# A change to a kernel

A Trainium2 kernel in Tile. Each change is traced through the code before it is run; then its result is given, and at the end why.

## The inputs

From the reference program:

~~~python
D_MODEL = 1024
BATCH = 1
SEQ = 512
DEPTH = 1
N_MIXERS = 4
MIX_W = D_MODEL // N_MIXERS
HEAD_DIM = 64
N_Q_HEADS = MIX_W // HEAD_DIM
N_KV_HEADS = 2
Q_PER_KV = N_Q_HEADS // N_KV_HEADS
KV_W = N_KV_HEADS * HEAD_DIM
GMLP_GROUPS = 4
GMLP_CHUNK = 128
CMP_LEN = 32
CMP_STRIDE = 16
CMP_HIDDEN = 128
SEL_BLOCK = 64
SEL_TOPK = 8
N_LOCAL_BLOCKS = 2
WINDOW = 512
Q_BLOCK = 128
CONF_KERNEL = 31
SCONV_KERNEL = 3
D_FF = 4 * D_MODEL
NSA_GATE_W = N_Q_HEADS * 3
IN_WIDTHS = (MIX_W, MIX_W, MIX_W, KV_W, KV_W, KV_W, KV_W, KV_W, KV_W, NSA_GATE_W, MIX_W, MIX_W, MIX_W, MIX_W, MIX_W)
IN_COLS = sum(IN_WIDTHS)
NEG_INF = -1e30
kernel_name = "hybrid_gated_nsa_gmlp_conv_block"
_first_inputs = setup_inputs
_narrow_inputs = setup_inputs
~~~

The reference program's inputs, by name, type and shape:

~~~text
x: float32 [1, 512, 1024]
norm1_g: float32 [1, 1024]
w_in: float32 [1, 1024, 2828]
gmlp_ln_g: float32 [1, 256]
gmlp_ln_b: float32 [1, 256]
gmlp_ws: float32 [1, 4, 128, 128]
gmlp_bs: float32 [1, 4, 128]
nsa_q_norm_g: float32 [1, 64]
nsa_k_norm_g: float32 [1, 3, 64]
nsa_cmp_pe: float32 [1, 2, 32, 64]
nsa_cmp_w1: float32 [1, 2, 2048, 128]
nsa_cmp_w2: float32 [1, 2, 128, 64]
conf_conv_w: float32 [1, 31, 256]
conf_conv_b: float32 [1, 256]
conf_ln_g: float32 [1, 256]
conf_ln_b: float32 [1, 256]
sconv_w: float32 [1, 3, 256]
w_branch: float32 [1, 4, 256, 1024]
w_gate: float32 [1, 1024, 4096]
b_gate: float32 [1, 4096]
w_out: float32 [1, 1024, 1024]
norm2_g: float32 [1, 1024]
w_mlp1: float32 [1, 1024, 4096]
w_mlp2: float32 [1, 4096, 1024]
~~~

## The kernel

This version passes the check below.

~~~python
from contextlib import ExitStack
import concourse.bass as bass
import concourse.tile as tile
from concourse import mybir
from concourse.masks import make_identity
from concourse._compat import with_exitstack
F32 = mybir.dt.float32
F32R = mybir.dt.float32r
I32 = mybir.dt.int32
AF = mybir.ActivationFunctionType
ALU = mybir.AluOpType
AX = mybir.AxisListType
PSUM = bass.MemoryType.PSUM
P = 128
S = 512
D = 1024
NT = S // P
KT = D // P
MW = 256
HD = 64
DFF = 4096
NF = DFF // P
NCMP = 31
CT = 31
HPW = 268
C_GU, C_GV, C_Q, C_KC, C_KS, C_KW, C_NG = 0, 256, 512, 768, 1024, 1280, 1536
C_CA, C_CB, C_SB, C_SC, C_SH = 1548, 1804, 2060, 2316, 2572
O_BG, O_CW, O_CB, O_CG, O_CLB, O_SW, O_PE, N_SM = 0, 32, 94, 96, 98, 100, 106, 138
R_LNG, R_LNB, R_QG, R_KG, N_ROW = 0, 256, 512, 576, 768
@with_exitstack
def block_kernel(ctx: ExitStack, tc: tile.TileContext, x, w_in, w_branch, w_gate, w_out,
                 w_mlp1, w_mlp2, cmp_w1, cmp_w2, ws_t, bs, smalls, rows, norm1_g, norm2_g, out):
    nc = tc.nc
    const = ctx.enter_context(tc.tile_pool(name="const", bufs=1))
    wp = ctx.enter_context(tc.tile_pool(name="wp", bufs=3))
    psp = ctx.enter_context(tc.tile_pool(name="psp", bufs=4, space=PSUM))
    left = ctx.enter_context(ExitStack())
    big = left.enter_context(tc.tile_pool(name="big", bufs=1))
    right = ctx.enter_context(ExitStack())
    br = right.enter_context(tc.tile_pool(name="br", bufs=1, side="right"))
    att_stack = right.enter_context(ExitStack())
    att = att_stack.enter_context(tc.tile_pool(name="att", bufs=1, side="right"))
    ncopy = [0]
    def ps(name, dt=F32):
        return psp.tile([P, 512], dt, tag="ps", name=name)
    def ps2(name, dt=F32):
        return psp.tile([P, 2, 512], dt, tag="ps2", name=name, bufs=2)
    def t4(name, shape, dt=F32):
        return br.tile(shape, dt, tag="t4", name=name, bufs=8)
    def f32(ap):
        return ap.bitcast(F32)
    def evac(out_, in_):
        ncopy[0] += 1
        if ncopy[0] % 2:
            nc.scalar.copy(out_, in_)
        else:
            nc.vector.tensor_copy(out_, in_)
    def split(src, hi, lo):
        nc.scalar.copy(hi, src)
        nc.vector.tensor_tensor(out=lo, in0=src, in1=f32(hi), op=ALU.subtract)
    def mm3(dst, l, r, start, stop):
        nc.tensor.matmul(dst, l[0], r[0], start=start, stop=False)
        nc.tensor.matmul(dst, l[0], r[1], start=False, stop=False)
        nc.tensor.matmul(dst, l[1], r[0], start=False, stop=stop)
    pieces = []
    made = []
    def piece(name, srcs, nk, pool=None):
        n = sum(a.shape[1] for a in srcs)
        st = {}
        def load():
            if st:
                return
            raw = wp.tile([P, 4 * HPW], F32, tag="raw", name=f"raw_{name}", bufs=4)
            rv = raw[:, : nk * n].rearrange("p (k c) -> p k c", k=nk)
            o = 0
            for a in srcs:
                nc.sync.dma_start(rv[:, :, o : o + a.shape[1]], a.rearrange("(k p) c -> p k c", p=P))
                o += a.shape[1]
            st["raw"] = raw[:, : nk * n]
        def make():
            load()
            v = [(pool() if pool else wp).tile([P, 4 * HPW], F32R, tag=tag, name=f"{tag}_{name}")[:, : nk * n]
                 for tag in ("hi", "lo")]
            split(st["raw"], v[0], v[1])
            return [a.rearrange("p (k c) -> p k c", k=nk) for a in v]
        pieces.append((load, make))
    def get(i, ahead):
        while len(made) < min(i + 1 + ahead, len(pieces)):
            made.append(pieces[len(made)][1]())
        for j in range(len(made), min(len(made) + 2, len(pieces))):
            pieces[j][0]()
        return made[i]
    nxt = [0]
    def take(n=1, ahead=2):
        r = [get(nxt[0] + i, ahead) for i in range(n)]
        nxt[0] += n
        return r
    def win(name, cols, tok):
        if tok:
            for h in range(2):
                piece(f"{name}{h}", [w_in[h * 512 : (h + 1) * 512, c : c + m] for c, m in cols], 4)
        else:
            for j in range(2):
                piece(f"{name}{j}", [w_in[:, cols[0][0] + j * P : cols[0][0] + (j + 1) * P]], 8)
    wop = []
    win("q", [(C_Q, 256), (C_NG, 12)], True)
    win("kv0", [(C_KS, 256)], True)
    win("kv1", [(C_KW, 256)], True)
    win("kc", [(C_KC, 256)], False)
    win("gv", [(C_GV, 256)], True)
    win("gu", [(C_GU, 256)], False)
    def gate_pieces(n):
        for c in range(4):
            for j in range(2):
                c0 = n * D + c * 256 + j * P
                piece(f"wg{n}{c}{j}", [w_gate[:, c0 : c0 + P]], 8)
            piece(f"wb{n}{c}", [w_branch[n, :, c * 256 : (c + 1) * 256]], 2)
    gate_pieces(0)
    for nm, c in (("cb", C_CB), ("ca", C_CA), ("sh", C_SH), ("sC", C_SC), ("sB", C_SB)):
        win(nm, [(c, 256)], False)
    gate_pieces(3)
    gate_pieces(1)
    gate_pieces(2)
    for q in range(2):
        for k in range(4):
            piece(f"wo{q}{k}", [w_out[k * 256 : (k + 1) * 256, q * 512 : (q + 1) * 512]], 2, lambda: wop[0])
    NH = NF // 2
    for fh in range(2):
        for f in range(fh * NH, (fh + 1) * NH):
            piece(f"m1_{f}", [w_mlp1[:, f * P : (f + 1) * P]], 8)
        for q in range(2):
            for f0 in range(fh * NH, (fh + 1) * NH, 2):
                piece(f"m2_{q}{f0}", [w_mlp2[f0 * P : f0 * P + 256, q * 512 : (q + 1) * 512]], 2)
    tasks = []
    now = [0]
    class Task:
        def __init__(self, gen, deps=()):
            self.gen, self.deps, self.at, self.done = gen, list(deps), None, False
            tasks.append(self)
        def step(self):
            try:
                self.at = now[0] + (next(self.gen) or 0)
            except StopIteration:
                self.done = True
                tasks.remove(self)
        def ready(self):
            if self.at is None:
                return all(d.done for d in self.deps)
            return now[0] >= self.at
    def tick(most=2):
        now[0] += 1
        n = 0
        for t in list(tasks):
            if n < most and not t.done and t.ready():
                t.step()
                n += 1
    def finish(*ts):
        for t in ts:
            while not t.done:
                for d in t.deps:
                    finish(d)
                t.step()
    def rsqrt(dst, src, scale, eps, name):
        pr, n = src.shape[0], src.shape[1]
        h = const.tile([P, 16], F32, tag="rs_h", name=f"rsh_{name}", bufs=2)[:pr, :n]
        t = const.tile([P, 16], F32, tag="rs_t", name=f"rst_{name}", bufs=2)[:pr, :n]
        nc.vector.tensor_scalar(out=h, in0=src, scalar1=scale, scalar2=eps, op0=ALU.mult, op1=ALU.add)
        di = dst.bitcast(I32)
        nc.vector.tensor_scalar(out=di, in0=h.bitcast(I32), scalar1=1, scalar2=None, op0=ALU.arith_shift_right)
        nc.vector.tensor_scalar(out=di, in0=di, scalar1=-1.0, scalar2=float(0x5F3759DF), op0=ALU.mult, op1=ALU.add)
        nc.vector.tensor_scalar_mul(h, h, -0.5)
        for _ in range(3):
            nc.vector.tensor_tensor(out=t, in0=dst, in1=dst, op=ALU.mult)
            nc.vector.tensor_tensor(out=t, in0=t, in1=h, op=ALU.mult)
            nc.vector.scalar_tensor_tensor(out=dst, in0=t, scalar=1.5, in1=dst, op0=ALU.add, op1=ALU.mult)
    g1row = br.tile([1, D], F32, tag="yb0", name="g1row")
    nc.scalar.dma_start(g1row, norm1_g)
    xts = []
    for t in range(NT):
        xt = t4(f"x_{t}", [P, D])
        nc.sync.dma_start(xt, x[t * P : (t + 1) * P, :])
        xts.append(xt)
        if t < 2:
            pieces[t][0]()
    ident = const.tile([P, P], F32, name="ident")
    make_identity(nc, ident)
    sm = const.tile([P, N_SM], F32, name="sm")
    nc.gpsimd.dma_start(sm, smalls)
    row = const.tile([P, N_ROW], F32, name="row")
    nc.gpsimd.dma_start(row, rows.partition_broadcast(P))
    ones = const.tile([P, P], F32, name="ones")
    nc.vector.memset(ones, 1.0)
    identr = const.tile([P, P], F32R, name="identr")
    nc.vector.tensor_copy(identr, ident)
    onem = const.tile([P, P], F32, name="onem")
    nc.vector.memset(onem, 1.0 / MW)
    dmask = const.tile([P, P], F32, name="dmask")
    nc.gpsimd.memset(dmask, 3.0e38)
    nc.gpsimd.affine_select(out=dmask, in_=dmask, pattern=[[-1, P]], compare_op=ALU.is_ge,
                            fill=-1.0e30, base=0, channel_multiplier=1)
    cmask = const.tile([P, NT, 32], F32, name="cmask")
    nc.gpsimd.memset(cmask, 3.0e38)
    nc.gpsimd.affine_select(out=cmask, in_=cmask, pattern=[[P, NT], [-16, 32]], compare_op=ALU.is_ge,
                            fill=-1.0e30, base=-31, channel_multiplier=1)
    cval = const.tile([P, NT, 32], F32, name="cval")
    nc.gpsimd.memset(cval, 1.0)
    nc.gpsimd.affine_select(out=cval, in_=cval, pattern=[[P, NT], [-16, 32]], compare_op=ALU.is_ge,
                            fill=0.0, base=-31, channel_multiplier=1)
    VBD = att.tile([P, 4, HD], F32, name="VBD")
    nc.gpsimd.memset(VBD, 0.0)
    w2 = att.tile([P, 2, HD], F32, name="w2")
    nc.gpsimd.dma_start(w2, cmp_w2.rearrange("j e d -> e j d"))
    hb = const.tile([P, 32], F32, name="hb")
    cg = const.tile([P, 8], F32, name="cg")
    def scaled_consts():
        nc.vector.tensor_scalar_mul(hb, sm[:, O_BG : O_BG + 32], 0.5)
        nc.vector.tensor_scalar_mul(cg[:, 0:4], sm[:, O_CG : O_CG + 4], 0.5)
        nc.vector.tensor_scalar_mul(cg[:, 4:8], sm[:, O_CG : O_CG + 4], 0.25)
    XH = big.tile([P, KT, S], F32R, name="XH")
    XL = big.tile([P, KT, S], F32R, name="XL")
    def grow(rowt, name):
        g = ps2(f"g_{name}")
        for h in range(2):
            nc.tensor.matmul(g[:, h, :], ones[0:1, :], rowt[:, h * 512 : (h + 1) * 512], start=True, stop=True)
        return g
    def norm_scale(xt, xs, g, ss, t, name):
        r = const.tile([P, 1], F32, tag="nr", name=f"r_{name}{t}", bufs=2)
        rsqrt(r, ss, 1.0 / D, 1e-6, f"{name}{t}")
        for h in range(2):
            sl = slice(h * 512, (h + 1) * 512)
            nc.vector.scalar_tensor_tensor(out=xs[:, sl], in0=xt[:, sl], scalar=r[:, 0:1], in1=g[:, h, :],
                                           op0=ALU.mult, op1=ALU.mult)
    def norm_tr(xs, t, name, H, L):
        for h in range(2):
            pt = ps(f"tr_{name}{t}{h}")
            for j in range(4):
                k = 4 * h + j
                nc.tensor.transpose(pt[:, j * P : (j + 1) * P], xs[:, k * P : (k + 1) * P], ident)
            split(pt.rearrange("p (j c) -> p j c", j=4), H[:, 4 * h : 4 * h + 4, t * P : (t + 1) * P],
                  L[:, 4 * h : 4 * h + 4, t * P : (t + 1) * P])
    QT = [att.tile([P, 4, S], F32R, name=f"QT{i}") for i in range(2)]
    KTT = att.tile([P, 2, 2, S], F32R, name="KTT")
    KCT = att.tile([P, 64], F32R, name="KCT")
    V = att.tile([P, NT, 2, P], F32, name="V")
    TG = att.tile([P, NT, 12], F32, name="TG")
    COE = att.tile([P, 3, NT, 4], F32, name="COE")
    SUM = att.tile([P, 3, NT, 4], F32, name="SUM")
    PC = att.tile([P, NT, P], F32, name="PC")
    YB = [br.tile([P, 2, S], F32R, tag=f"yb{i}", name=f"YB{i}") for i in range(2)]
    def head_norm(acc_view, nh, gcol, sc, t, name):
        w = nh * HD
        raw = att.tile([P, 256], F32, tag="hraw", name=f"hraw_{name}{t}", bufs=2)
        nc.scalar.copy(raw[:, :w], acc_view)
        sq = att.tile([P, 256], F32, tag="hsq", name=f"hsq_{name}{t}", bufs=1)
        nc.vector.tensor_tensor(out=sq[:, :w], in0=raw[:, :w], in1=raw[:, :w], op=ALU.mult)
        ss = att.tile([P, 4], F32, tag="hss", name=f"hss_{name}{t}", bufs=2)
        nc.vector.tensor_reduce(out=ss[:, :nh], in_=sq[:, :w].rearrange("p (h d) -> p h d", d=HD), axis=AX.X, op=ALU.add)
        r = att.tile([P, 4], F32, tag="hr", name=f"hr_{name}{t}", bufs=2)
        rsqrt(r[:, :nh], ss[:, :nh], 1.0 / HD, 1e-6, f"{name}{t}")
        rv = raw[:, :w].rearrange("p (h d) -> p h d", d=HD)
        nc.vector.tensor_tensor(out=rv, in0=rv, in1=r[:, :nh].unsqueeze(2).to_broadcast([P, nh, HD]), op=ALU.mult)
        gb = row[:, gcol : gcol + HD].unsqueeze(1).to_broadcast([P, nh, HD])
        if sc is None:
            nc.vector.tensor_tensor(out=rv, in0=rv, in1=gb, op=ALU.mult)
        else:
            nc.vector.scalar_tensor_tensor(out=rv, in0=rv, scalar=sc, in1=gb, op0=ALU.mult, op1=ALU.mult)
        return rv
    def q_task(t, acc):
        nc.scalar.activation(out=TG[:, t, :], in_=acc[:, 256:268], func=AF.Tanh, scale=0.5)
        qv = head_norm(acc[:, :256], 4, R_QG, 0.125, t, "q")
        dup = att.tile([P, 2, 4, 2, HD], F32R, tag="pT", name=f"qdup_{t}", bufs=2)
        qb = qv.unsqueeze(2).to_broadcast([P, 4, 2, HD])
        nc.scalar.copy(dup[:, 0], qb)
        nc.vector.tensor_tensor(out=dup[:, 1], in0=qb, in1=f32(dup[:, 0]), op=ALU.subtract)
        yield 5
        pt = ps2(f"qtr_{t}", F32R)
        for i in range(2):
            for h in range(4):
                nc.tensor.transpose(pt[:, i, h * P : (h + 1) * P], dup[:, i, h, :, :].rearrange("p a d -> p (a d)"), identr)
            evac(QT[i][:, :, t * P : (t + 1) * P], f32(pt[:, i, :]).rearrange("p (h c) -> p h c", h=4))
    def k_task(b, t, acc):
        nc.scalar.copy(V[:, t, b, :], acc[:, 128:256])
        kv = head_norm(acc[:, :128], 2, R_KG + HD * (b + 1), None, t, f"k{b}")
        kk = att.tile([P, 2, 2, HD], F32R, tag="kcat", name=f"kcat{b}_{t}", bufs=2)
        nc.scalar.copy(kk[:, :, 0, :], kv)
        nc.vector.tensor_tensor(out=kk[:, :, 1, :], in0=kv, in1=f32(kk[:, :, 0, :]), op=ALU.subtract)
        yield 6
        pt = ps(f"ktr{b}_{t}", F32R)
        for g in range(2):
            nc.tensor.transpose(pt[:, g * P : (g + 1) * P], kk[:, g, :, :].rearrange("p a d -> p (a d)"), identr)
        evac(KTT[:, b, :, t * P : (t + 1) * P], f32(pt[:, :256]).rearrange("p (g c) -> p g c", g=2))
    def cmp_task(j, acc):
        w1 = []
        for half in range(2):
            w = t4(f"w1_{j}{half}", [P, 8, P])
            nc.sync.dma_start(w, cmp_w1[j, half * 1024 : (half + 1) * 1024, :].rearrange("(k p) c -> p k c", p=P))
            w1.append(w)
        kc = t4(f"kc_{j}", [P, S])
        nc.scalar.copy(kc, acc)
        kc2 = t4(f"kc2_{j}", [P, 2, S])
        nc.gpsimd.dma_start(kc2[0:64, 1, :], kc[64:128, :])
        nc.gpsimd.dma_start(kc2[64:128, 0, 0:511], kc[0:64, 1:512])
        nc.vector.tensor_copy(kc2[0:64, 0, :], kc[0:64, :])
        nc.vector.tensor_copy(kc2[64:128, 1, 0:511], kc[64:128, 1:512])
        blk = t4(f"blk_{j}", [P, 16, 2, NCMP])
        pe = sm[:, O_PE + 16 * j : O_PE + 16 * j + 16]
        for h in range(2):
            base = kc2[:, h, :].rearrange("p (n s) -> p s n", s=16)
            for u in range(2):
                nc.vector.tensor_tensor(
                    out=blk[:, 8 * u : 8 * u + 8, h, :], in0=base[:, 0:16:2, u : u + NCMP],
                    in1=pe[:, 8 * u : 8 * u + 8].unsqueeze(2).to_broadcast([P, 8, NCMP]), op=ALU.add)
        yield 5
        hp_ = ps(f"hid_{j}")
        for lp in range(16):
            nc.tensor.matmul(hp_[:, :62], w1[lp // 8][:, lp % 8, :], blk[:, lp, :, :].rearrange("p h n -> p (h n)"),
                             start=lp == 0, stop=lp == 15)
            if lp % 4 == 3 and lp < 15:
                yield 0
        hv = hp_[:, :62].rearrange("p (h n) -> p h n", h=2)
        if j == 0:
            hT = att.tile([P, 2, 32], F32, name="hT0")
            nc.gpsimd.memset(hT, 0.0)
            nc.scalar.activation(out=hT[:, :, :NCMP], in_=hv, func=AF.Gelu_apprx_tanh)
            yield 1
            kp = ps("kcmp")
            nc.tensor.matmul(kp[:64, :HD], hT.rearrange("p h n -> p (h n)"), w2[:, 0, :], start=True, stop=True)
            kr = att.tile([64, HD], F32, name="kr")
            nc.scalar.copy(kr, kp[:64, :HD])
            sq = att.tile([64, HD], F32, name="ksq")
            nc.vector.tensor_tensor(out=sq, in0=kr, in1=kr, op=ALU.mult)
            ss = att.tile([64, 1], F32, name="kss")
            nc.vector.tensor_reduce(out=ss, in_=sq, axis=AX.X, op=ALU.add)
            r = att.tile([64, 1], F32, name="krr")
            rsqrt(r, ss, 1.0 / HD, 1e-6, "kc")
            nc.vector.scalar_tensor_tensor(out=kr, in0=kr, scalar=r[:, 0:1], in1=row[:64, R_KG : R_KG + HD],
                                           op0=ALU.mult, op1=ALU.mult)
            kk = att.tile([64, 2, HD], F32R, name="kccat")
            nc.scalar.copy(kk[:, 0, :], kr)
            nc.vector.tensor_tensor(out=kk[:, 1, :], in0=kr, in1=f32(kk[:, 0, :]), op=ALU.subtract)
            yield 4
            pt = ps("kctr", F32R)
            nc.tensor.transpose(pt[:, :64], kk.rearrange("p a d -> p (a d)"), identr[:64, :64])
            nc.vector.tensor_copy(KCT, f32(pt[:, :64]))
        else:
            hT = att.tile([P, 2, 2, 32], F32, name="hT1")
            nc.gpsimd.memset(hT, 0.0)
            for dup_ in range(2):
                nc.scalar.activation(out=hT[:, :, dup_, :NCMP], in_=hv, func=AF.Gelu_apprx_tanh)
            yield 1
            vp = ps("vcmp")
            nc.tensor.matmul(vp[:, :HD], hT.rearrange("p a b n -> p (a b n)"), w2[:, 1, :], start=True, stop=True)
            for h in range(4):
                nc.vector.tensor_copy(VBD[32 * h : 32 * h + 32, h, :], vp[32 * h : 32 * h + 32, :HD])
    def cmp_softmax():
        sc = ps("scmp")
        for t in range(NT):
            for h in range(4):
                o = (t * 4 + h) * 32
                g = h // 2
                for i in range(2):
                    nc.tensor.matmul(sc[:, o : o + 32], QT[i][:, h, t * P : (t + 1) * P],
                                     KCT[:, 32 * g : 32 * g + 32], start=i == 0, stop=i == 1)
            if t < NT - 1:
                yield 0
        s4 = sc.rearrange("p (t h n) -> p t h n", t=NT, h=4)
        e4 = t4("e4", [P, NT, 4, 32])
        nc.vector.tensor_tensor(out=e4, in0=s4, in1=cmask.unsqueeze(2).to_broadcast([P, NT, 4, 32]), op=ALU.min)
        m = att.tile([P, NT * 4], F32, name="cm")
        e3 = e4.rearrange("p t h n -> p (t h) n")
        nc.vector.tensor_reduce(out=m, in_=e3, axis=AX.X, op=ALU.max)
        nc.vector.tensor_tensor(out=e3, in0=e3, in1=m.unsqueeze(2).to_broadcast([P, NT * 4, 32]), op=ALU.subtract)
        nc.scalar.activation(out=e3, in_=e3, func=AF.Exp)
        nc.vector.tensor_reduce(out=SUM[:, 0].rearrange("p t h -> p (t h)"), in_=e3, axis=AX.X, op=ALU.add)
        pc4 = PC.rearrange("p t (h n) -> p t h n", h=4)
        nc.vector.tensor_tensor(out=pc4, in0=e4, in1=cval.unsqueeze(2).to_broadcast([P, NT, 4, 32]), op=ALU.mult)
    pvs = {}
    def attn_head(t, h):
        g = h // 2
        w = (t + 1) * P
        sl = slice(t * P, w)
        sc = ps2(f"s_{t}{h}")
        for b in range(2):
            for i in range(2):
                nc.tensor.matmul(sc[:, b, :w], QT[i][:, h, sl], KTT[:, b, g, :w], start=i == 0, stop=i == 1)
        nc.vector.tensor_tensor(out=sc[:, :, sl], in0=sc[:, :, sl], in1=dmask.unsqueeze(1).to_broadcast([P, 2, P]),
                                op=ALU.min)
        m = att.tile([P, 2], F32, tag="mx", name=f"mx_{t}{h}", bufs=3)
        nc.vector.tensor_reduce(out=m, in_=sc[:, :, :w], axis=AX.X, op=ALU.max, negate=True)
        p_ = att.tile([P, 2, S], F32, tag="pp", name=f"p_{t}{h}", bufs=2)
        for b in range(2):
            nc.scalar.activation(out=p_[:, b, :w], in_=sc[:, b, :w], func=AF.Exp, bias=m[:, b : b + 1],
                                 accum_out=SUM[:, b + 1, t, h : h + 1])
        yield 3
        pt = ps2(f"pt_{t}{h}")
        pT = att.tile([P, 2, S], F32, tag="pT", name=f"pT_{t}{h}", bufs=2)
        for b in range(2):
            for k in range(t + 1):
                nc.tensor.transpose(pt[:, b, k * P : (k + 1) * P], p_[:, b, k * P : (k + 1) * P], ident)
            nc.scalar.copy(pT[:, b, :w], pt[:, b, :w])
        yield 2
        if h == 0:
            pvs[t] = ps(f"pv_{t}")
        pv = pvs[t].rearrange("p (b h d) -> p b h d", b=2, h=4)
        for b in range(2):
            for k in range(t + 1):
                nc.tensor.matmul(pv[:, b, h, :], pT[:, b, k * P : (k + 1) * P], V[:, k, b, g * HD : (g + 1) * HD],
                                 start=k == 0, stop=k == t)
    def attn_out(t):
        pv = pvs[t].rearrange("p (b h d) -> p b h d", b=2, h=4)
        c3 = COE[:, :, t, :]
        nc.vector.reciprocal(out=c3, in_=SUM[:, :, t, :])
        tg = TG[:, t, :].rearrange("p (h b) -> p b h", b=3)
        gt = att.tile([P, 3, 4], F32, tag="gtt", name=f"gtt_{t}", bufs=2)
        nc.vector.tensor_scalar(out=gt, in0=tg, scalar1=0.25, scalar2=0.25, op0=ALU.mult, op1=ALU.add)
        nc.vector.tensor_tensor(out=c3, in0=c3, in1=gt, op=ALU.mult)
        y2 = att.tile([P, 2, 4, HD], F32, tag="y2", name=f"y2_{t}", bufs=1)
        nc.vector.tensor_tensor(out=y2, in0=pv, in1=COE[:, 1:3, t, :].unsqueeze(3).to_broadcast([P, 2, 4, HD]), op=ALU.mult)
        pt = ps(f"pct_{t}")
        nc.tensor.transpose(pt[:, :P], PC[:, t, :], ident)
        pct = att.tile([P, P], F32, tag="pct", name=f"pcts_{t}", bufs=1)
        nc.scalar.copy(pct, pt[:, :P])
        yield 1
        pvc = ps(f"pvc_{t}")
        nc.tensor.matmul(pvc[:, :256], pct, VBD.rearrange("p h d -> p (h d)"), start=True, stop=True)
        y = att.tile([P, 4, HD], F32, tag="yb", name=f"yb_{t}", bufs=1)
        nc.vector.tensor_tensor(out=y, in0=pvc[:, :256].rearrange("p (h d) -> p h d", h=4),
                                in1=COE[:, 0, t, :].unsqueeze(2).to_broadcast([P, 4, HD]), op=ALU.mult)
        nc.vector.tensor_tensor(out=y, in0=y, in1=y2[:, 0], op=ALU.add)
        nc.vector.tensor_tensor(out=y, in0=y, in1=y2[:, 1], op=ALU.add)
        yield 2
        yt = ps(f"ytr_{t}")
        yf = y.rearrange("p h d -> p (h d)")
        for c in range(2):
            nc.tensor.transpose(yt[:, c * P : (c + 1) * P], yf[:, c * P : (c + 1) * P], ident)
        split(yt[:, :256].rearrange("p (c s) -> p c s", c=2), YB[0][:, :, t * P : (t + 1) * P],
              YB[1][:, :, t * P : (t + 1) * P])
    st_a = {}
    def a_consts():
        wb = t4("WB", [P, 6, P])
        nc.gpsimd.dma_start(wb[:, :4, :], ws_t)
        nc.gpsimd.affine_select(out=wb[:, :4, :], in_=wb[:, :4, :], pattern=[[0, 4], [1, P]], compare_op=ALU.is_ge,
                                fill=0.0, base=0, channel_multiplier=-1)
        for g in range(4):
            nc.gpsimd.dma_start(wb[64 * (g % 2) : 64 * (g % 2) + 64, 4 + g // 2, :], bs[g : g + 1, :].partition_broadcast(64))
        st_a["wb"] = wb
        st_a["VL"] = t4("VL", [P, NT, MW])
    def a_norm(t, acc):
        z = st_a["VL"][:, t, :]
        nc.scalar.activation(out=z, in_=acc[:, :MW], func=AF.Gelu_apprx_tanh)
        st = br.tile([P, 6], F32, tag="st", name=f"st_{t}", bufs=2)
        nc.vector.bn_stats(out=st, in_=z)
        mv = br.tile([P, 2], F32, tag="mv", name=f"mv_{t}", bufs=2)
        nc.vector.bn_aggr(out=mv, in_=st)
        r = br.tile([P, 1], F32, tag="lr", name=f"lr_{t}", bufs=2)
        rsqrt(r, mv[:, 1:2], 1.0, 1e-5, f"ln{t}")
        nc.vector.tensor_scalar(out=z, in0=z, scalar1=mv[:, 0:1], scalar2=r[:, 0:1], op0=ALU.subtract, op1=ALU.mult)
        nc.vector.tensor_tensor(out=z, in0=z, in1=row[:, R_LNG : R_LNG + MW], op=ALU.mult)
        nc.vector.tensor_tensor(out=z, in0=z, in1=row[:, R_LNB : R_LNB + MW], op=ALU.add)
        return
        yield
    def a_mix(j):
        VL, wb = st_a["VL"], st_a["wb"]
        if j == 0:
            st_a["Y"] = [t4(f"YA{i}", [P, 2, S], F32R) for i in range(2)]
        YA, GU = st_a["Y"], st_a["GU"]
        pm = ps(f"gm_{j}")
        for n in range(NT):
            for gg in range(2):
                nc.tensor.matmul(pm[64 * gg : 64 * gg + 64, n * P : (n + 1) * P],
                                 VL[:, n, j * P + 64 * gg : j * P + 64 * gg + 64], wb[:, 2 * j + gg, :],
                                 start=True, stop=True)
            if n == 1:
                yield 0
        m = GU[:, j, :]
        q = t4(f"gmx_{j}", [P, S])
        nc.vector.tensor_tensor(out=q.rearrange("p (n t) -> p n t", n=NT), in0=pm.rearrange("p (n t) -> p n t", n=NT),
                                in1=wb[:, 4 + j, :].unsqueeze(1).to_broadcast([P, NT, P]), op=ALU.add)
        nc.vector.scalar_tensor_tensor(out=m, in0=q, scalar=0.5, in1=m, op0=ALU.mult, op1=ALU.mult)
        split(m, YA[0][:, j, :], YA[1][:, j, :])
    st_c = {}
    def c_task(j):
        Z, cv = st_c["Z"], st_c["cv"]
        for k in range(CT):
            wc = sm[:, O_CW + 31 * j + k : O_CW + 31 * j + k + 1]
            if k == 0:
                nc.vector.tensor_scalar(out=cv[:, j, :], in0=Z[:, j, 0:S], scalar1=wc,
                                        scalar2=sm[:, O_CB + j : O_CB + j + 1], op0=ALU.mult, op1=ALU.add)
            else:
                nc.vector.scalar_tensor_tensor(out=cv[:, j, :], in0=Z[:, j, k : k + S], scalar=wc,
                                               in1=cv[:, j, :], op0=ALU.mult, op1=ALU.add)
            yield 1
    def c_tail():
        yield 8
        cv = st_c["cv"]
        mu = ps("cmu")
        for j in range(2):
            nc.tensor.matmul(mu, onem, cv[:, j, :], start=j == 0, stop=j == 1)
        sq = t4("csq", [P, 2, S])
        for j in range(2):
            nc.vector.tensor_tensor(out=cv[:, j, :], in0=cv[:, j, :], in1=mu, op=ALU.subtract)
            nc.scalar.activation(out=sq[:, j, :], in_=cv[:, j, :], func=AF.Square)
        yield 2
        var = ps("cvar")
        for j in range(2):
            nc.tensor.matmul(var, onem, sq[:, j, :], start=j == 0, stop=j == 1)
        rs = t4("crs", [P, 2, S])
        v, r, q = rs[:, 0, :], rs[:, 1, :], sq[:, 0, :]
        nc.vector.tensor_scalar_add(v, var, 1e-5)
        nc.scalar.activation(out=q, in_=v, func=AF.Sqrt)
        nc.vector.reciprocal(out=r, in_=q)
        nc.vector.tensor_tensor(out=q, in0=r, in1=r, op=ALU.mult)
        nc.vector.tensor_tensor(out=q, in0=q, in1=v, op=ALU.mult)
        nc.vector.tensor_scalar(out=q, in0=q, scalar1=-0.5, scalar2=1.5, op0=ALU.mult, op1=ALU.add)
        nc.vector.tensor_tensor(out=r, in0=r, in1=q, op=ALU.mult)
        yield 1
        YC = [t4(f"YC{i}", [P, 2, S], F32R) for i in range(2)]
        for j in range(2):
            z = cv[:, j, :]
            th = sq[:, j, :]
            nc.vector.tensor_tensor(out=z, in0=z, in1=r, op=ALU.mult)
            nc.scalar.activation(out=th, in_=z, func=AF.Tanh, scale=cg[:, j : j + 1], bias=cg[:, 2 + j : 3 + j])
            nc.vector.tensor_scalar(out=z, in0=z, scalar1=cg[:, 4 + j : 5 + j], scalar2=cg[:, 6 + j : 7 + j],
                                    op0=ALU.mult, op1=ALU.add)
            nc.vector.scalar_tensor_tensor(out=z, in0=th, scalar=1.0, in1=z, op0=ALU.add, op1=ALU.mult)
            split(z, YC[0][:, j, :], YC[1][:, j, :])
        st_c["Y"] = YC
    g1 = grow(g1row, "n1")
    def norm1(t):
        ss = const.tile([P, 1], F32, tag="ss", name=f"ss1_{t}", bufs=2)
        xs = t4(f"xs_{t}", [P, D])
        nc.scalar.activation(out=xs, in_=xts[t], func=AF.Square, accum_out=ss)
        norm_scale(xts[t], xs, g1, ss, t, "n1")
        norm_tr(xs, t, "n1", XH, XL)
    norm1(0)
    norm1(1)
    def proj_tok(name, n, done, between=None):
        w = take(2, 1)
        for t in range(NT):
            acc = ps(f"{name}_{t}")
            for kk in range(KT):
                hi, lo = w[kk // 4]
                sl = slice(t * P, (t + 1) * P)
                mm3(acc[:, :n], (XH[:, kk, sl], XL[:, kk, sl]), (hi[:, kk % 4, :], lo[:, kk % 4, :]),
                    kk == 0, kk == KT - 1)
                if kk == 3:
                    tick()
            done(t, acc)
            if between:
                between(t)
            tick()
    def proj_T(name, done, j):
        (hi, lo), = take()
        acc = ps(f"{name}_{j}")
        for kk in range(KT):
            mm3(acc, (hi[:, kk, :], lo[:, kk, :]), (XH[:, kk, :], XL[:, kk, :]), kk == 0, kk == KT - 1)
            if kk % 2 and kk < KT - 1:
                tick()
        done(j, acc)
        tick()
    tq = []
    proj_tok("q", 268, lambda t, a: tq.append(Task(q_task(t, a))), lambda t: norm1(t + 2) if t < 2 else None)
    scaled_consts()
    tk = []
    for b in range(2):
        proj_tok(f"kv{b}", 256, lambda t, a: tk.append(Task(k_task(b, t, a))))
    tcmp = []
    for j in range(2):
        proj_T("kc", lambda j, a: tcmp.append(Task(cmp_task(j, a))), j)
    tsm = Task(cmp_softmax(), tq + [tcmp[0]])
    prev = tq + tk
    heads = []
    outs = []
    for t in range(NT):
        for h in range(4):
            d = (prev if not heads else []) + ([heads[-2]] if len(heads) > 1 else [])
            heads.append(Task(attn_head(t, h), d))
        outs.append(Task(attn_out(t), heads[-4:] + [tsm, tcmp[1]]))
    a_consts()
    ta = []
    proj_tok("gv", 256, lambda t, a: ta.append(Task(a_norm(t, a))))
    st_a["GU"] = t4("GU", [P, 2, S])
    def gu_done(j, acc):
        nc.scalar.activation(out=st_a["GU"][:, j, :], in_=acc, func=AF.Gelu_apprx_tanh)
        ta.append(Task(a_mix(j), ta[:4]))
    for j in range(2):
        proj_T("gu", gu_done, j)
    MIX = big.tile([P, KT, S], F32, name="MIX")
    MH, ML = [], []
    def gate_branch(i, n, Yf):
        last = i == 3
        Y = None
        for c4 in range(4):
            gts = []
            for j in range(2):
                dt = 2 * c4 + j
                (hi, lo), = take()
                acc = ps(f"gt{n}_{dt}")
                for kk in range(KT):
                    mm3(acc, (hi[:, kk, :], lo[:, kk, :]), (XH[:, kk, :], XL[:, kk, :]), kk == 0, kk == KT - 1)
                    if kk % 2:
                        tick()
                gt = br.tile([P, S], F32, tag="gt", name=f"g{n}_{dt}", bufs=4)
                nc.scalar.activation(out=gt, in_=acc, func=AF.Tanh, scale=0.5, bias=hb[:, n * KT + dt : n * KT + dt + 1])
                gts.append(gt)
            if Y is None:
                Y = Yf()
            w, = take()
            for j in range(2):
                dt = 2 * c4 + j
                gt = gts[j]
                pp = ps(f"pj{n}_{dt}")
                sl = slice(j * P, (j + 1) * P)
                for c in range(2):
                    mm3(pp, (w[0][:, c, sl], w[1][:, c, sl]), (Y[0][:, c, :], Y[1][:, c, :]), c == 0, c == 1)
                mx = MIX[:, dt, :]
                if i == 0:
                    nc.vector.scalar_tensor_tensor(out=mx, in0=gt, scalar=1.0, in1=pp, op0=ALU.add, op1=ALU.mult)
                else:
                    nc.vector.scalar_tensor_tensor(out=gt, in0=gt, scalar=1.0, in1=pp, op0=ALU.add, op1=ALU.mult)
                    (nc.vector if last else nc.gpsimd).tensor_tensor(out=mx, in0=mx, in1=gt, op=ALU.add)
                if last:
                    if dt % 2 == 0:
                        MH.append(t4(f"MH{dt}", [P, 2, S], F32R))
                        ML.append(t4(f"ML{dt}", [P, 2, S], F32R))
                    split(mx, MH[-1][:, dt % 2, :], ML[-1][:, dt % 2, :])
                tick()
    def ya():
        finish(*ta)
        return st_a["Y"]
    gate_branch(0, 0, ya)
    st_c["tcb"] = t4("tcb", [P, 2, S])
    for j in range(2):
        proj_T("cb", lambda j, a: nc.scalar.activation(out=st_c["tcb"][:, j, :], in_=a, func=AF.Tanh, scale=0.5), j)
    st_c["Z"] = t4("Z", [P, 2, S + CT - 1])
    nc.gpsimd.memset(st_c["Z"][:, :, 0 : CT - 1], 0.0)
    st_c["cv"] = t4("cv", [P, 2, S])
    tcv = []
    def ca_done(j, acc):
        ca = br.tile([P, S], F32, tag="gt", name=f"ca_{j}", bufs=4)
        nc.scalar.activation(out=ca, in_=acc, func=AF.Copy, scale=0.5)
        nc.vector.scalar_tensor_tensor(out=st_c["Z"][:, j, CT - 1 :], in0=st_c["tcb"][:, j, :], scalar=1.0, in1=ca,
                                       op0=ALU.add, op1=ALU.mult)
        tcv.append(Task(c_task(j), tcv[:1]))
    for j in range(2):
        proj_T("ca", ca_done, j)
    tct = Task(c_tail(), tcv)
    sh = t4("sh", [P, 2, S])
    for j in range(2):
        proj_T("sh", lambda j, a: nc.scalar.copy(sh[:, j, :], a), j)
    u = t4("u", [P, 2, S + 2])
    nc.gpsimd.memset(u[:, :, 0:2], 0.0)
    cd = sh
    def sc_done(j, acc):
        nc.vector.tensor_tensor(out=u[:, j, 2:], in0=acc, in1=sh[:, j, :], op=ALU.mult)
        w0 = O_SW + 3 * j
        hw = br.tile([P, 2], F32, tag="hw", name=f"hw_{j}", bufs=2)
        nc.vector.tensor_scalar_mul(hw, sm[:, w0 + 1 : w0 + 3], 0.5)
        nc.vector.tensor_scalar(out=cd[:, j, :], in0=u[:, j, 0:S], scalar1=sm[:, w0 : w0 + 1], scalar2=0.5,
                                op0=ALU.mult, op1=ALU.mult)
        for k in range(2):
            nc.vector.scalar_tensor_tensor(out=cd[:, j, :], in0=u[:, j, k + 1 : k + 1 + S], scalar=hw[:, k : k + 1],
                                           in1=cd[:, j, :], op0=ALU.mult, op1=ALU.add)
    for j in range(2):
        proj_T("sC", sc_done, j)
    YD = [t4(f"YD{i}", [P, 2, S], F32R) for i in range(2)]
    def sb_done(j, acc):
        nc.vector.tensor_tensor(out=cd[:, j, :], in0=acc, in1=cd[:, j, :], op=ALU.mult)
        split(cd[:, j, :], YD[0][:, j, :], YD[1][:, j, :])
    for j in range(2):
        proj_T("sB", sb_done, j)
    gate_branch(1, 3, lambda: YD)
    def yb():
        finish(*outs)
        return YB
    gate_branch(2, 1, yb)
    att_stack.close()
    wop.append(att_stack.enter_context(tc.tile_pool(name="wop", bufs=4, side="right", reuse_waits="tile")))
    def yc():
        finish(tct)
        return st_c["Y"]
    gate_branch(3, 2, yc)
    assert not tasks
    left.close()
    mp = ctx.enter_context(tc.tile_pool(name="mp", bufs=1, reuse_waits="tile"))
    X1 = mp.tile([P, NT, D], F32, name="X1")
    for t in range(NT):
        nc.scalar.dma_start(X1[:, t, :], x[t * P : (t + 1) * P, :])
    HH = mp.tile([P, KT, S], F32R, name="HH")
    HL = mp.tile([P, KT, S], F32R, name="HL")
    SS2 = mp.tile([P, NT, 2], F32, name="SS2")
    g2row = mp.tile([1, D], F32, tag="hs", name="g2row", bufs=2)
    nc.scalar.dma_start(g2row, norm2_g)
    hss = {}
    def tr_task(t):
        yield 3
        norm_tr(hss[t], t, "n2", HH, HL)
    ttr = []
    for q in range(2):
        cs = slice(q * 512, (q + 1) * 512)
        wo = take(4, 0)
        for t in range(NT):
            acc = ps(f"wo_{q}{t}")
            for kk in range(KT):
                w = wo[kk // 2]
                sl = slice(t * P, (t + 1) * P)
                mm3(acc, (MH[kk // 2][:, kk % 2, sl], ML[kk // 2][:, kk % 2, sl]),
                    (w[0][:, kk % 2, :], w[1][:, kk % 2, :]), kk == 0, kk == KT - 1)
                if kk % 2:
                    tick()
            if q == 1 and t == 0:
                g2 = grow(g2row, "n2")
            nc.vector.tensor_tensor(out=X1[:, t, cs], in0=X1[:, t, cs], in1=acc, op=ALU.add)
            hs = mp.tile([P, D], F32, tag="hs", name=f"hs_{q}{t}", bufs=2)
            nc.scalar.activation(out=hs[:, cs], in_=X1[:, t, cs], func=AF.Square, accum_out=SS2[:, t, q : q + 1])
            if q == 1:
                ss = const.tile([P, 1], F32, tag="ss", name=f"ss2_{t}", bufs=2)
                nc.vector.tensor_tensor(out=ss, in0=SS2[:, t, 0:1], in1=SS2[:, t, 1:2], op=ALU.add)
                norm_scale(X1[:, t, :], hs, g2, ss, t, "n2")
                hss[t] = hs
                ttr.append(Task(tr_task(t)))
    right.close()
    hp = right.enter_context(tc.tile_pool(name="hp", bufs=16, side="right", reuse_waits="tile"))
    hid = {}
    def mlp1_part(acc, w, a, b):
        hi, lo = w
        for kk in range(KT):
            mm3(acc[:, a:b], (hi[:, kk, :], lo[:, kk, :]), (HH[:, kk, a:b], HL[:, kk, a:b]), kk == 0, kk == KT - 1)
            if kk % 2:
                tick()
    def mlp1_done(f, acc):
        r = hp.tile([P, S], F32, tag="rl", name=f"rl_{f}", bufs=2)
        nc.scalar.activation(out=r, in_=acc, func=AF.Relu)
        nc.vector.tensor_tensor(out=r, in0=r, in1=r, op=ALU.mult)
        hh = hp.tile([P, S], F32R, tag="hdh", name=f"hdh_{f}")
        hl = hp.tile([P, S], F32R, tag="hdl", name=f"hdl_{f}")
        split(r, hh, hl)
        hid[f] = (hh, hl)
    for fh in range(2):
        f = fh * NH
        if fh == 0:
            finish(*ttr[:2])
            w = take(3, 0)
            accs = [ps(f"h_{f + j}") for j in range(3)]
            for j in range(3):
                mlp1_part(accs[j], w[j], 0, 256)
            finish(*ttr)
            for j in range(3):
                mlp1_part(accs[j], w[j], 256, 512)
                mlp1_done(f + j, accs[j])
            f += 3
        while f < (fh + 1) * NH:
            w, = take()
            acc = ps(f"h_{f}")
            mlp1_part(acc, w, 0, 512)
            mlp1_done(f, acc)
            f += 1
        for q in range(2):
            cs = slice(q * 512, (q + 1) * 512)
            if q == 0:
                acc = [ps(f"o_{fh}{q}{t}") for t in range(NT)]
            else:
                a2 = [ps2(f"o_{fh}{q}{t}") for t in range(2)]
                acc = [a2[t // 2][:, t % 2, :] for t in range(NT)]
            for fp in range(NH // 2):
                f0 = fh * NH + 2 * fp
                w, = take()
                for t in range(NT):
                    sl = slice(t * P, (t + 1) * P)
                    for j in range(2):
                        h = hid[f0 + j]
                        mm3(acc[t], (h[0][:, sl], h[1][:, sl]), (w[0][:, j, :], w[1][:, j, :]),
                            fp == 0 and j == 0, fp == NH // 2 - 1 and j == 1)
            for t in range(NT):
                nc.vector.tensor_tensor(out=X1[:, t, cs], in0=X1[:, t, cs], in1=acc[t], op=ALU.add)
                if fh == 1:
                    nc.sync.dma_start(out[t * P : (t + 1) * P, cs], X1[:, t, cs])
    right.close()
_INS = ["x", "w_in", "w_branch", "w_gate", "w_out", "w_mlp1", "w_mlp2", "cmp_w1", "cmp_w2", "ws_t", "bs",
        "smalls", "rows", "norm1", "norm2"]
def kernel(**inputs):
    import numpy as _np
    import concourse.bacc as _bacc
    from concourse.bass_utils import run_bass_kernel_spmd as _run
    i = {k: _np.asarray(v) for k, v in inputs.items()}
    def cols(a):
        a = a.reshape(-1, a.shape[-1])
        return a.reshape(a.shape[0], -1, P).transpose(2, 1, 0).reshape(P, -1)
    pe = i["nsa_cmp_pe"][0].reshape(2, 16, P).transpose(2, 0, 1).reshape(P, 32)
    a = {
        "x": i["x"][0],
        "w_in": i["w_in"][0],
        "w_branch": i["w_branch"][0],
        "w_gate": i["w_gate"][0],
        "w_out": i["w_out"][0],
        "w_mlp1": i["w_mlp1"][0],
        "w_mlp2": i["w_mlp2"][0],
        "cmp_w1": i["nsa_cmp_w1"][0],
        "cmp_w2": i["nsa_cmp_w2"][0],
        "ws_t": i["gmlp_ws"][0].transpose(2, 0, 1),
        "bs": i["gmlp_bs"][0],
        "smalls": _np.concatenate([cols(i["b_gate"]), cols(i["conf_conv_w"][0]), cols(i["conf_conv_b"]),
                                   cols(i["conf_ln_g"]), cols(i["conf_ln_b"]), cols(i["sconv_w"][0]), pe], axis=1),
        "rows": _np.concatenate([i["gmlp_ln_g"][0], i["gmlp_ln_b"][0], i["nsa_q_norm_g"][0],
                                 i["nsa_k_norm_g"][0].reshape(-1)])[None],
        "norm1": i["norm1_g"],
        "norm2": i["norm2_g"],
    }
    nc = _bacc.Bacc("TRN2", target_bir_lowering=False, num_devices=1)
    arrays, args = {}, []
    for name in _INS:
        v = _np.ascontiguousarray(a[name])
        arrays[f"in_{name}_dram"] = v
        args.append(nc.dram_tensor(f"in_{name}_dram", v.shape, mybir.dt.from_np(v.dtype), kind="ExternalInput").ap())
    args.append(nc.dram_tensor("out_0_dram", (S, D), F32, kind="ExternalOutput").ap())
    with tile.TileContext(nc) as tc:
        block_kernel(tc, *args)
    r = _run(nc, [arrays], core_ids=[0])
    return r.results[0]["out_0_dram"].reshape(1, S, D)
~~~

## The check

Each version is built for the chip and then run in the instruction-level simulator with its race detector on. The run must end, and the outputs must be finite and agree with the reference within bounds. A version can fail by a data race, a semaphore race, a deadlock, NaN or inf, wrong values, a read of memory that it has not written, or a refusal by the build. The simulator fills memory that was never written with NaN and refuses most reads of bytes that still belong to an earlier tile. Tile gives a tile its slot at its first write; tiles of one tag take their slots in the order in which the code first writes them, while other ready work may be reordered; a deadlock over slots is found when the kernel is built.

## Change 1, to the kernel above

~~~diff
--- before.py
+++ after.py
@@ -55,15 +55,19 @@
             nc.scalar.copy(out_, in_)
         else:
             nc.vector.tensor_copy(out_, in_)
-    def split(src, hi, lo):
-        nc.scalar.copy(hi, src)
-        nc.vector.tensor_tensor(out=lo, in0=src, in1=f32(hi), op=ALU.subtract)
+    pin = [True]
+    def pinned(ins):
+        return tc.keep_in_program_order(ins) if pin[0] else ins
+    def split(src, hi, lo, eng=None):
+        pinned(nc.scalar.copy(hi, src))
+        pinned((eng or nc.vector).tensor_tensor(out=lo, in0=src, in1=f32(hi), op=ALU.subtract))
     def mm3(dst, l, r, start, stop):
         nc.tensor.matmul(dst, l[0], r[0], start=start, stop=False)
         nc.tensor.matmul(dst, l[0], r[1], start=False, stop=False)
         nc.tensor.matmul(dst, l[1], r[0], start=False, stop=stop)
     pieces = []
     made = []
+    early = ("q0", "q1")
     def piece(name, srcs, nk, pool=None):
         n = sum(a.shape[1] for a in srcs)
         st = {}
@@ -81,7 +85,7 @@
             load()
             v = [(pool() if pool else wp).tile([P, 4 * HPW], F32R, tag=tag, name=f"{tag}_{name}")[:, : nk * n]
                  for tag in ("hi", "lo")]
-            split(st["raw"], v[0], v[1])
+            split(st["raw"], v[0], v[1], nc.gpsimd if name in early else None)
             return [a.rearrange("p (k c) -> p k c", k=nk) for a in v]
         pieces.append((load, make))
     def get(i, ahead):
@@ -164,15 +168,15 @@
         pr, n = src.shape[0], src.shape[1]
         h = const.tile([P, 16], F32, tag="rs_h", name=f"rsh_{name}", bufs=2)[:pr, :n]
         t = const.tile([P, 16], F32, tag="rs_t", name=f"rst_{name}", bufs=2)[:pr, :n]
-        nc.vector.tensor_scalar(out=h, in0=src, scalar1=scale, scalar2=eps, op0=ALU.mult, op1=ALU.add)
+        pinned(nc.vector.tensor_scalar(out=h, in0=src, scalar1=scale, scalar2=eps, op0=ALU.mult, op1=ALU.add))
         di = dst.bitcast(I32)
-        nc.vector.tensor_scalar(out=di, in0=h.bitcast(I32), scalar1=1, scalar2=None, op0=ALU.arith_shift_right)
-        nc.vector.tensor_scalar(out=di, in0=di, scalar1=-1.0, scalar2=float(0x5F3759DF), op0=ALU.mult, op1=ALU.add)
-        nc.vector.tensor_scalar_mul(h, h, -0.5)
+        pinned(nc.vector.tensor_scalar(out=di, in0=h.bitcast(I32), scalar1=1, scalar2=None, op0=ALU.arith_shift_right))
+        pinned(nc.vector.tensor_scalar(out=di, in0=di, scalar1=-1.0, scalar2=float(0x5F3759DF), op0=ALU.mult, op1=ALU.add))
+        pinned(nc.vector.tensor_scalar_mul(h, h, -0.5))
         for _ in range(3):
-            nc.vector.tensor_tensor(out=t, in0=dst, in1=dst, op=ALU.mult)
-            nc.vector.tensor_tensor(out=t, in0=t, in1=h, op=ALU.mult)
-            nc.vector.scalar_tensor_tensor(out=dst, in0=t, scalar=1.5, in1=dst, op0=ALU.add, op1=ALU.mult)
+            pinned(nc.vector.tensor_tensor(out=t, in0=dst, in1=dst, op=ALU.mult))
+            pinned(nc.vector.tensor_tensor(out=t, in0=t, in1=h, op=ALU.mult))
+            pinned(nc.vector.scalar_tensor_tensor(out=dst, in0=t, scalar=1.5, in1=dst, op0=ALU.add, op1=ALU.mult))
     g1row = br.tile([1, D], F32, tag="yb0", name="g1row")
     nc.scalar.dma_start(g1row, norm1_g)
     xts = []
@@ -228,8 +232,8 @@
         rsqrt(r, ss, 1.0 / D, 1e-6, f"{name}{t}")
         for h in range(2):
             sl = slice(h * 512, (h + 1) * 512)
-            nc.vector.scalar_tensor_tensor(out=xs[:, sl], in0=xt[:, sl], scalar=r[:, 0:1], in1=g[:, h, :],
-                                           op0=ALU.mult, op1=ALU.mult)
+            pinned(nc.vector.scalar_tensor_tensor(out=xs[:, sl], in0=xt[:, sl], scalar=r[:, 0:1], in1=g[:, h, :],
+                                                  op0=ALU.mult, op1=ALU.mult))
     def norm_tr(xs, t, name, H, L):
         for h in range(2):
             pt = ps(f"tr_{name}{t}{h}")
@@ -251,7 +255,7 @@
         w = nh * HD
         raw = att.tile([P, 256], F32, tag="hraw", name=f"hraw_{name}{t}", bufs=2)
         nc.scalar.copy(raw[:, :w], acc_view)
-        sq = att.tile([P, 256], F32, tag="hsq", name=f"hsq_{name}{t}", bufs=1)
+        sq = acc_view
         nc.vector.tensor_tensor(out=sq[:, :w], in0=raw[:, :w], in1=raw[:, :w], op=ALU.mult)
         ss = att.tile([P, 4], F32, tag="hss", name=f"hss_{name}{t}", bufs=2)
         nc.vector.tensor_reduce(out=ss[:, :nh], in_=sq[:, :w].rearrange("p (h d) -> p h d", d=HD), axis=AX.X, op=ALU.add)
@@ -268,11 +272,11 @@
     def q_task(t, acc):
         nc.scalar.activation(out=TG[:, t, :], in_=acc[:, 256:268], func=AF.Tanh, scale=0.5)
         qv = head_norm(acc[:, :256], 4, R_QG, 0.125, t, "q")
-        dup = att.tile([P, 2, 4, 2, HD], F32R, tag="pT", name=f"qdup_{t}", bufs=2)
+        dup = t4(f"qdup_{t}", [P, 2, 4, 2, HD], F32R)
         qb = qv.unsqueeze(2).to_broadcast([P, 4, 2, HD])
         nc.scalar.copy(dup[:, 0], qb)
         nc.vector.tensor_tensor(out=dup[:, 1], in0=qb, in1=f32(dup[:, 0]), op=ALU.subtract)
-        yield 5
+        yield 8
         pt = ps2(f"qtr_{t}", F32R)
         for i in range(2):
             for h in range(4):
@@ -281,10 +285,10 @@
     def k_task(b, t, acc):
         nc.scalar.copy(V[:, t, b, :], acc[:, 128:256])
         kv = head_norm(acc[:, :128], 2, R_KG + HD * (b + 1), None, t, f"k{b}")
-        kk = att.tile([P, 2, 2, HD], F32R, tag="kcat", name=f"kcat{b}_{t}", bufs=2)
+        kk = att.tile([P, 2, 2, HD], F32R, tag="kcat", name=f"kcat{b}_{t}", bufs=4)
         nc.scalar.copy(kk[:, :, 0, :], kv)
         nc.vector.tensor_tensor(out=kk[:, :, 1, :], in0=kv, in1=f32(kk[:, :, 0, :]), op=ALU.subtract)
-        yield 6
+        yield 9
         pt = ps(f"ktr{b}_{t}", F32R)
         for g in range(2):
             nc.tensor.transpose(pt[:, g * P : (g + 1) * P], kk[:, g, :, :].rearrange("p a d -> p (a d)"), identr)
@@ -310,7 +314,7 @@
                 nc.vector.tensor_tensor(
                     out=blk[:, 8 * u : 8 * u + 8, h, :], in0=base[:, 0:16:2, u : u + NCMP],
                     in1=pe[:, 8 * u : 8 * u + 8].unsqueeze(2).to_broadcast([P, 8, NCMP]), op=ALU.add)
-        yield 5
+        yield 9
         hp_ = ps(f"hid_{j}")
         for lp in range(16):
             nc.tensor.matmul(hp_[:, :62], w1[lp // 8][:, lp % 8, :], blk[:, lp, :, :].rearrange("p h n -> p (h n)"),
@@ -526,15 +530,20 @@
             split(z, YC[0][:, j, :], YC[1][:, j, :])
         st_c["Y"] = YC
     g1 = grow(g1row, "n1")
+    xss = {}
     def norm1(t):
         ss = const.tile([P, 1], F32, tag="ss", name=f"ss1_{t}", bufs=2)
         xs = t4(f"xs_{t}", [P, D])
-        nc.scalar.activation(out=xs, in_=xts[t], func=AF.Square, accum_out=ss)
+        pinned(nc.scalar.activation(out=xs, in_=xts[t], func=AF.Square, accum_out=ss))
         norm_scale(xts[t], xs, g1, ss, t, "n1")
-        norm_tr(xs, t, "n1", XH, XL)
+        xss[t] = xs
+    def norm1_tr(t):
+        norm_tr(xss[t], t, "n1", XH, XL)
     norm1(0)
+    norm1_tr(0)
+    get(1, 0)
     norm1(1)
-    def proj_tok(name, n, done, between=None):
+    def proj_tok(name, n, done, mid=None):
         w = take(2, 1)
         for t in range(NT):
             acc = ps(f"{name}_{t}")
@@ -545,9 +554,9 @@
                     kk == 0, kk == KT - 1)
                 if kk == 3:
                     tick()
+                    if mid:
+                        mid(t)
             done(t, acc)
-            if between:
-                between(t)
             tick()
     def proj_T(name, done, j):
         (hi, lo), = take()
@@ -558,8 +567,14 @@
                 tick()
         done(j, acc)
         tick()
+    def q_mid(t):
+        if t < 3:
+            norm1_tr(t + 1)
+        if t < 2:
+            norm1(t + 2)
     tq = []
-    proj_tok("q", 268, lambda t, a: tq.append(Task(q_task(t, a))), lambda t: norm1(t + 2) if t < 2 else None)
+    proj_tok("q", 268, lambda t, a: tq.append(Task(q_task(t, a))), q_mid)
+    pin[0] = False
     scaled_consts()
     tk = []
     for b in range(2):
@@ -762,16 +777,20 @@
             else:
                 a2 = [ps2(f"o_{fh}{q}{t}") for t in range(2)]
                 acc = [a2[t // 2][:, t % 2, :] for t in range(NT)]
-            for fp in range(NH // 2):
-                f0 = fh * NH + 2 * fp
+            def out_mm(fp, t, w):
+                sl = slice(t * P, (t + 1) * P)
+                for j in range(2):
+                    h = hid[fh * NH + 2 * fp + j]
+                    mm3(acc[t], (h[0][:, sl], h[1][:, sl]), (w[0][:, j, :], w[1][:, j, :]),
+                        fp == 0 and j == 0, fp == NH // 2 - 1 and j == 1)
+            for fp in range(NH // 2 - 2):
                 w, = take()
                 for t in range(NT):
-                    sl = slice(t * P, (t + 1) * P)
-                    for j in range(2):
-                        h = hid[f0 + j]
-                        mm3(acc[t], (h[0][:, sl], h[1][:, sl]), (w[0][:, j, :], w[1][:, j, :]),
-                            fp == 0 and j == 0, fp == NH // 2 - 1 and j == 1)
+                    out_mm(fp, t, w)
+            w = take(2, 1)
             for t in range(NT):
+                for i in range(2):
+                    out_mm(NH // 2 - 2 + i, t, w[i])
                 nc.vector.tensor_tensor(out=X1[:, t, cs], in0=X1[:, t, cs], in1=acc[t], op=ALU.add)
                 if fh == 1:
                     nc.sync.dma_start(out[t * P : (t + 1) * P, cs], X1[:, t, cs])
~~~

### Trace

**Step 1, the diff in order.**
- `split` gains `eng`. Its two instructions, all of `rsqrt`, the `norm_scale` products and the norm1 Square go through `pinned`, which calls `tc.keep_in_program_order` while `pin[0]` is true.
- Pieces q0 and q1 do the subtract on `nc.gpsimd`.
- `head_norm`: `sq` becomes `acc_view` in PSUM, and tag `hsq` disappears.
- `q_task`: `dup` moves from tag `pT` to `t4`, yield 5 to 8.
- `k_task`: `kcat` bufs 2 to 4, yield 6 to 9. `cmp_task`: yield 5 to 9.
- norm1 is split into `norm1` and `norm1_tr`. `get(1, 0)` is added and `q_mid` replaces `between`.
- The MLP output loop does the last two `fp` values per `t`, with `take(2, 1)`.

**Step 2, GpSimd subtract.** Does it touch PSUM? Its operands are `st["raw"]`, `v[0]` and `v[1]`, all SBUF pool tiles. The `norm_tr` splits read PSUM but pass no `eng`, so they stay on `nc.vector`. GpSimd runs this fp32 subtract; here it is only slower. Shapes match at `nk * n` = 1072 columns.

**Step 3, `sq = acc_view`.** VectorE writes fp32 into PSUM with both inputs in SBUF (`raw`), and the reduce then has one PSUM input. The Trainium skill's PSUM page allows 4-byte VectorE writes and one PSUM tensor input. `raw` is copied from acc first, a tracked write-after-read. The tanh reads acc columns 256:268 and the V copy reads 128:256; these are other columns of the same bank on ScalarE, and Tile serialises two engines on one bank. Nobody reads the overwritten columns afterwards.

**Step 4, norm order.** Who writes `XH` before it is read?
- Before the loop: norm1(0), tr(0), norm1(1).
- mid(0): tr(1), norm1(2). mid(1): tr(2), norm1(3). mid(2): tr(3).

Each `xss[t]` exists before its tr, and each tr(t+1) is traced before q_(t+1) matmuls. `g1` (ps2) is last read at mid(1).

**Step 5, pieces.** `get(1, 0)` makes q0 and q1 and loads two more, so four raws fill four slots. `take(2, 1)` then makes the third hi/lo (three bufs), and the fifth raw reuses q0's slot, already split. No live tile is displaced.

**Step 6, pinned region and slots.** Could order plus slots form a cycle? `t4` writes run x_0..3, xs_0, xs_1, xs_2, qdup_0 (8), then xs_3 as ninth, which takes x_0, whose last reader is norm1(0). qdup_1..3 take the slots of earlier x_ and xs_ tiles as these free. `ps` holds q_t plus two tr tiles, at most 3 of 4. The `rs_h`, `ss` and `nr` tiles are consumed where they are made. Plain code order therefore runs, and pins cannot close a loop there. The definition of `keep_in_program_order` is not printed.

**Step 7, ticks.** q projection covers ticks 1–8, kv0 9–16, kv1 17–24, kc 25–32.
- q_task first steps fall at 2, 4, 6, 8 and resume at 10, 12, 14, 16.
- k first steps fall at 10, 12, ..., 24 and resume at 19, 21, ..., 33.

At tick 18 k10 writes a fifth `kcat` while k00's transposes come at tick 19. Is that a cycle? Those transposes need `kcat0_0`, `identr` and a `ps` slot after kv1_1. kv1_0's acc is freed by the V copy and the reduce, neither needing the new kcat. Pins are off, so the transposes may go first. The third `hraw` waits on the same chain, which is open.

**Step 8, heads.** heads[1] has no deps; might it read `pvs[0]` before head 0 sets it? At tick 33 k13 finishes (1) and head 0 starts (2), so head 1 starts at 34. Head 0 resumes at 36 and 38; head 1 at 37 and 39. `pvs[0]` is set at 38. K and V for block 0 were written by tick 27.

**Step 9, `t4` with the delayed cmp.** cmp0 starts at 28 and resumes at 37; cmp1 starts at 32. Live at 32: w1, w1, blk of cmp0 plus five of cmp1, exactly 8. Then kc_1 and kc2_1 free, WB and VL take them, again 8. cmp0's three free at tick 40, before GU is written ahead of tick 44.

**Step 10, `ps` at the crowded point.** a_norm(2) and (3) lose ticks 38–43 to cmp and heads. Code order then holds gv_2, gv_3, pv_0, gu_0 and asks for kcmp at 41. The gelu reading gv_2 needs only acc and VL, already given, so it can be issued earlier. pv_0 truly waits for `scmp` at tick 46, yet it is the only such tile: pv_1 needs head 4, which starts at 48. Three slots rotate through hid_1, gu_1, kctr, vcmp, scmp. No cycle.

**Step 11, space.** Bytes per partition, padded to 32:
- const 7776; wp 10 × 4288 = 42880; big 49152.
- br: 8 × 4352 (Z) + 8192 + 8192 + 256 = 51456.
- att, kcat at 4096 and no hsq: 1536 + 16384 + 8192 + 256 + 4096 + 576 + 2048 (PC) + 2048 (hraw) + 128 + 8192 (pT) + 4096 + 768 + 64 + 1024 + 64 + 96 + 8192 (pp) + 128 + 2048 + 512 + 1024 = 61472.

The sum is 212736, against about 212,800. It fits by about 100 bytes; the hsq removal pays half of kcat's growth.

**Step 12, output loop.** `range(6)` runs fp 0..5, then fp 6 and 7 per t. start is at fp 0, j 0; stop at fp 7, j 1; the sum order per acc is unchanged. Each acc has its own bank, so the VectorE add of acc[t] sits beside matmuls in other banks. `take(2, 1)` needs two live weights plus one ahead, which is three bufs; the displaced one belongs to fp 5, already fully used. `out_mm` reads `fh` and `acc` in the same iteration.

**Step 13, weighing.** No printed line yields a race, stale read or cycle. The riskiest places are the margin of about 100 bytes, closed by the sum in step 11, and the early fifth kcat, closed because `ktr0_0` depends on nothing behind it. The unseen ordering call remains a residual doubt. The forecast is that the version passes.

Verdict before the run: it passes the check (chance of passing: 79 in 100).

### Result

The version passed the check.

## Why change 1 passed

A near version deadlocked:

~~~text
DeadlockException: Deadlock detected!
Tile qdup_2_453 (needed by I-454, InstTensorCopy from kernel.py::273) is waiting for a slot of tag 'pT' of pool 'att' (bufs=2); all of that tag's slots are held by qdup_0_312, qdup_1_400.
If the tiles on a line above must be live at the same time, raise bufs= for their tag or give some of them another tag.
  line 816, in kernel: with tile.TileContext(nc, linearize=True) as tc:
~~~

From that version to this one (the hunks that bear on the fault; 9 others are left out):

~~~diff
--- before.py
+++ after.py
@@ -56,7 +56,10 @@
         else:
             nc.vector.tensor_copy(out_, in_)
-    def split(src, hi, lo):
-        nc.scalar.copy(hi, src)
-        nc.vector.tensor_tensor(out=lo, in0=src, in1=f32(hi), op=ALU.subtract)
+    pin = [True]
+    def pinned(ins):
+        return tc.keep_in_program_order(ins) if pin[0] else ins
+    def split(src, hi, lo, eng=None):
+        pinned(nc.scalar.copy(hi, src))
+        pinned((eng or nc.vector).tensor_tensor(out=lo, in0=src, in1=f32(hi), op=ALU.subtract))
     def mm3(dst, l, r, start, stop):
         nc.tensor.matmul(dst, l[0], r[0], start=start, stop=False)
@@ -269,9 +273,9 @@
         nc.scalar.activation(out=TG[:, t, :], in_=acc[:, 256:268], func=AF.Tanh, scale=0.5)
         qv = head_norm(acc[:, :256], 4, R_QG, 0.125, t, "q")
-        dup = att.tile([P, 2, 4, 2, HD], F32R, tag="pT", name=f"qdup_{t}", bufs=2)
+        dup = t4(f"qdup_{t}", [P, 2, 4, 2, HD], F32R)
         qb = qv.unsqueeze(2).to_broadcast([P, 4, 2, HD])
         nc.scalar.copy(dup[:, 0], qb)
         nc.vector.tensor_tensor(out=dup[:, 1], in0=qb, in1=f32(dup[:, 0]), op=ALU.subtract)
-        yield 5
+        yield 8
         pt = ps2(f"qtr_{t}", F32R)
         for i in range(2):
@@ -282,8 +286,8 @@
         nc.scalar.copy(V[:, t, b, :], acc[:, 128:256])
         kv = head_norm(acc[:, :128], 2, R_KG + HD * (b + 1), None, t, f"k{b}")
-        kk = att.tile([P, 2, 2, HD], F32R, tag="kcat", name=f"kcat{b}_{t}", bufs=2)
+        kk = att.tile([P, 2, 2, HD], F32R, tag="kcat", name=f"kcat{b}_{t}", bufs=4)
         nc.scalar.copy(kk[:, :, 0, :], kv)
         nc.vector.tensor_tensor(out=kk[:, :, 1, :], in0=kv, in1=f32(kk[:, :, 0, :]), op=ALU.subtract)
-        yield 6
+        yield 9
         pt = ps(f"ktr{b}_{t}", F32R)
         for g in range(2):
@@ -559,6 +568,12 @@
         done(j, acc)
         tick()
+    def q_mid(t):
+        if t < 3:
+            norm1_tr(t + 1)
+        if t < 2:
+            norm1(t + 2)
     tq = []
-    proj_tok("q", 268, lambda t, a: tq.append(Task(q_task(t, a))), lambda t: norm1(t + 2) if t < 2 else None)
+    proj_tok("q", 268, lambda t, a: tq.append(Task(q_task(t, a))), q_mid)
+    pin[0] = False
     scaled_consts()
     tk = []
@@ -814,5 +833,5 @@
         args.append(nc.dram_tensor(f"in_{name}_dram", v.shape, mybir.dt.from_np(v.dtype), kind="ExternalInput").ap())
     args.append(nc.dram_tensor("out_0_dram", (S, D), F32, kind="ExternalOutput").ap())
-    with tile.TileContext(nc, linearize=True) as tc:
+    with tile.TileContext(nc) as tc:
         block_kernel(tc, *args)
     r = _run(nc, [arrays], core_ids=[0])
~~~

The near version broke at `qdup`. The near version forces program order with `linearize=True` and keeps `tag="pT"` with `bufs=2` and `yield 5`. First steps fall at ticks 2, 4 and 6, while the transposes that read `qdup_0` come at tick 7. `qdup_2` is therefore wanted before `qdup_0` is released, and the message names that: `pT` is held by `qdup_0` and `qdup_1`.

The version after change 1 differs in two protecting lines. `dup = t4(...)` takes `qdup` out of `pT` into an eight-slot tag. Its four first steps (2, 4, 6, 8) precede the first transposes at tick 10, and the earlier `x_` and `xs_` tiles free in code order. `tile.TileContext(nc)` drops the whole-program order. Instructions through `pinned` still go through `tc.keep_in_program_order`, and `pin[0] = False` ends that after the q projection.

`kcat` still needs that freedom. Its fifth tile is written at tick 18, the first one's transposes are written at tick 19, and `bufs=4`. Unpinned, those transposes may be issued first. The kernel before the change passed with `pT` at two slots and no `linearize`, so reordering alone could also save it. The deciding rule, slots given in code order while ready work may move, is stated with the check. This kernel under `linearize=True` was not run.

On a chip. No chip run of this version is shown, and a pass in the simulator leaves that open.

The trace in hindsight. The forecast was right. Step 7 decided it: it found the fifth `kcat` one tick before the first release and closed it on "Pins are off, so the transposes may go first". Step 6 counted `qdup` into `t4`'s eight slots, though neither step said that two `pT` slots would fall short in program order. The recount agrees: resumes at 10 and 19, head 4 at tick 48, 212736 bytes against about 212,800. Step 6 rested on the unprinted `keep_in_program_order`. The pass settles that doubt, the margin of about 100 bytes, and the slot questions for the build only.

To carry over. When a change pins instructions to program order or lengthens a task's `yield`, count by tick how many tiles of each tag are first written before the oldest one's last reader. Where that exceeds `bufs`, check that the reader is still free to be issued earlier.
